# A change to a kernel

A Trainium2 kernel in Tile. Each change is traced through the code before it is run; then its result is given, and at the end why.

## The inputs

From the reference program:

~~~python
D_MODEL = 1024
BATCH = 1
SEQ = 256
DEPTH = 1
CTX_LEN = 256
GRID_W = 64
F_GROUPS = 4
F_GROUP_DIM = 128
F_DIM = F_GROUPS * F_GROUP_DIM
NQK_HEADS = 4
NV_HEADS = 8
DK = 128
DV = 128
QK_DIM = NQK_HEADS * DK
V_DIM = NV_HEADS * DV
QKV_DIM = 2 * QK_DIM + V_DIM
CONV_K = 3
CHUNK = 64
BETA_OFF = QKV_DIM
A_OFF = BETA_OFF + 2 * NV_HEADS
GDN_IN_COLS = A_OFF + 2 * NV_HEADS
Z_OFF = GDN_IN_COLS
F_OFF = Z_OFF + V_DIM
GA_OFF = F_OFF + F_DIM
GB_OFF = GA_OFF + D_MODEL
IN_COLS = GB_OFF + D_MODEL
N_EXPERTS = 32
TOP_K = 4
D_EXPERT = D_MODEL
SWIGLU_ALPHA = 1.702
SWIGLU_LIMIT = 7.0
MOE_BLOCK = 128
EPS = 1e-6
kernel_name = 'hybrid_fnet_gdn_moe_dit_block'
_drawn_inputs = setup_inputs
def setup_inputs(seed: int = 0) -> dict:
    key = jax.random.key(seed)
    ks = jax.random.split(key, 32)
    D = D_MODEL
    nrm = lambda k, shape, s: jax.random.normal(k, shape, jnp.float32) * s
    dt = jnp.exp(jax.random.uniform(ks[11], (DEPTH, 2, NV_HEADS), jnp.float32, math.log(1e-3), math.log(1e-1)))
    return {
        'x': nrm(ks[0], (BATCH, SEQ, D), 1.0),
        'c': nrm(ks[1], (BATCH, D), 1.0),
        'ctx': nrm(ks[2], (BATCH, CTX_LEN, D), 1.0),
        'c_ctx': nrm(ks[3], (D,), 1.0),
        'w_mod': nrm(ks[4], (DEPTH, D, 6 * D), 0.5 * D ** -0.5),
        'b_mod': nrm(ks[5], (DEPTH, 6 * D), 0.02),
        'norm1_g': 1.0 + nrm(ks[6], (DEPTH, D), 0.05),
        'norm2_g': 1.0 + nrm(ks[7], (DEPTH, D), 0.05),
        'w_in': nrm(ks[8], (DEPTH, D, IN_COLS), D ** -0.5),
        'conv_w': nrm(ks[9], (DEPTH, CONV_K, CONV_K, QKV_DIM), 1.0 / CONV_K),
        'a_log': jnp.log(jax.random.uniform(ks[10], (DEPTH, 2, NV_HEADS), jnp.float32, 1.0, 16.0)),
        'dt_bias': dt + jnp.log(-jnp.expm1(-dt)),
        'gdn_norm_g': 1.0 + nrm(ks[12], (DEPTH, DV), 0.05),
        'w_fourier_out': nrm(ks[13], (DEPTH, F_DIM, D), F_DIM ** -0.5),
        'w_gdn_out': nrm(ks[14], (DEPTH, V_DIM, D), V_DIM ** -0.5),
        'w_merge_out': nrm(ks[15], (DEPTH, D, D), D ** -0.5),
        'w_router': nrm(ks[16], (DEPTH, D, N_EXPERTS), D ** -0.5),
        'b_router': nrm(ks[17], (DEPTH, N_EXPERTS), 0.01),
        'w_gate': nrm(ks[18], (DEPTH, N_EXPERTS, D, D_EXPERT), D ** -0.5),
        'b_gate': nrm(ks[19], (DEPTH, N_EXPERTS, D_EXPERT), 0.01),
        'w_up': nrm(ks[20], (DEPTH, N_EXPERTS, D, D_EXPERT), D ** -0.5),
        'b_up': nrm(ks[21], (DEPTH, N_EXPERTS, D_EXPERT), 0.01),
        'w_down': nrm(ks[22], (DEPTH, N_EXPERTS, D_EXPERT, D), D_EXPERT ** -0.5),
        'b_down': nrm(ks[23], (DEPTH, N_EXPERTS, D), 0.01),
        'final_norm_g': 1.0 + nrm(ks[24], (D,), 0.05),
    }
def setup_inputs(seed=0):
    import zlib
    import numpy as np
    out = dict(_drawn_inputs(seed))
    spreads = {}
    factors = {'ctx': 4.506,
     'c_ctx': 5.917,
     'norm1_g': 3.125,
     'gdn_norm_g': 6.589,
     'b_router': 40.194,
     'b_gate': 64.0,
     'b_up': 64.0,
     'b_down': 64.0,
     'norm2_g': 6.104}
    for name, (base, spread) in spreads.items():
        noise = np.random.default_rng([zlib.crc32(name.encode()), seed]).standard_normal(out[name].shape)
        drawn = base * np.exp(spread * noise) if base else spread * noise
        out[name] = __import__('jax').numpy.asarray(drawn.astype(out[name].dtype))
    for name, factor in factors.items():
        out[name] = (out[name] * factor).astype(out[name].dtype)
    return out
~~~

## The kernel

This version passes the check below. Parts that the changes do not touch are left out, as marked.

~~~python
from contextlib import ExitStack
import numpy as np
import concourse.bass as bass
import concourse.tile as tile
from concourse import mybir
from concourse._compat import with_exitstack
F32 = mybir.dt.float32
U32 = mybir.dt.uint32
AF = mybir.ActivationFunctionType
ALU = mybir.AluOpType
AX = mybir.AxisListType
PSUM = bass.MemoryType.PSUM
D = 1024
EPS = 1e-6
DK = 128
NE = 32
CAP = 64
NPG = 16
KOFF, QOFF, VOFF, BOFF, ZOFF, FOFF, GAOFF, GBOFF = 512, 0, 1024, 2048, 2080, 3104, 3616, 4640
_C = {}
_o = 0
for _n, _w in (("ident", 128), ("mle", 128), ("mge", 128), ("mgt", 128), ("mlt", 128), ("par0", 128), ("par1", 128),
               ("cgt", 64), ("clt", 64), ("cle", 64), ("cge", 64), ("sel", 32), ("before", 128), ("ones", 128),
               ("iota", 64), ("cl", 1024), ("cc", 128), ("sc", 128)):
    _C[_n] = (_o, _w)
    _o += _w
NCST = _o
NEARLY = _C["cl"][0]
def _constants():
    a = np.zeros((128, NCST), np.float32)
    def put(n, v):
        o, w = _C[n]
        a[:, o:o + w] = v
    t = np.arange(128)[:, None]
    i = np.arange(128)[None, :]
    same = (t // 64) == (i // 64)
    put("ident", t == i)
    put("mle", same & (t <= i))
    put("mge", same & (t >= i))
    put("mgt", same & (t > i))
    put("mlt", same & (t < i))
    put("par0", np.broadcast_to(t < 64, (128, 128)))
    put("par1", np.broadcast_to(t >= 64, (128, 128)))
    j = np.arange(64)[None, :]
    tl = t % 64
    put("cgt", tl > j)
    put("clt", tl < j)
    put("cle", tl <= j)
    put("cge", tl >= j)
    put("sel", (t % 32) == np.arange(32)[None, :])
    put("before", t < i)
    put("ones", 1.0)
    put("iota", np.broadcast_to(j, (128, 64)))
    pos = np.arange(256)
    ang = 2.0 * np.pi * ((pos[:, None] * pos[None, :]) % 256) / 256.0
    cs = np.concatenate([np.cos(ang), np.sin(ang)], axis=1) / 16.0
    put("cl", cs.reshape(2, 128, 512).transpose(1, 0, 2).reshape(128, 1024))
    ang = 2.0 * np.pi * ((t * i) % 128) / 128.0
    put("cc", np.cos(ang) / np.sqrt(128.0))
    put("sc", -np.sin(ang) / np.sqrt(128.0))
    return a
@with_exitstack
def hybrid_block(es: ExitStack, tc: tile.TileContext, cst, x, c, ctx, c_ctx, w_mod, b_mod, norm1_g, norm2_g, w_in,
                 conv_w, a_log, dt_bias, gdn_norm_g, w_fourier_out, w_gdn_out, w_merge_out, w_router, b_router,
                 w_gate, b_gate, w_up, b_up, w_down, b_down, final_norm_g, out, dbg=None, upto=99):
    nc = tc.nc
    V, A, G, PE, SP = nc.vector, nc.scalar, nc.gpsimd, nc.tensor, nc.sync
    mm = PE.matmul
    cp = es.enter_context(tc.tile_pool(name="cp", bufs=1))
    pg = es.enter_context(tc.tile_pool(name="pg", bufs=NPG))
    t1 = es.enter_context(ExitStack())
    tmp = t1.enter_context(tc.tile_pool(name="tmp", bufs=2))
    ps = t1.enter_context(tc.tile_pool(name="ps", bufs=1, space=PSUM))
    _nb = {"pj": 2, "tp": 2, "sc": 4}
    def P(tag):
        return ps.tile([128, 512], F32, name="ps_" + tag, tag=tag, bufs=_nb[tag])
    def T(tag, bufs=2, n=512):
        return tmp.tile([128, n], F32, name=tag, tag=tag, bufs=bufs)
    def page(name):
        return pg.tile([128, 2048], F32, name=name, tag="pg")
    def load(src, name, eng=None):
        t_ = page(name)
        n = src.shape[1]
        (eng or SP).dma_start(out=t_.rearrange("p (a b) -> p a b", a=n), in_=src)
        return t_.rearrange("p (a b) -> p a b", a=n)
    def kview(w):
        return w.rearrange("(k p) n -> p k n", p=128)
    x0_pg = load(x[0].rearrange("(t p) d -> p t d", p=128), "x0_pg")
    ctx_pg = load(ctx[0].rearrange("(t p) d -> p t d", p=128), "ctx_pg")
    rows_a = T("vT", 2)[:, 0:128]
    rows_b = T("vT", 2)[0:56, 0:128]
    cw_rows = conv_w[0].rearrange("a b (j p) -> (a b j) p", p=128)
    A.dma_start(out=rows_b[16:24, :], in_=c[0].rearrange("(k p) -> k p", p=128))
    A.dma_start(out=rows_b[24:32, :], in_=c_ctx.rearrange("(k p) -> k p", p=128))
    A.dma_start(out=rows_b[32:40, :], in_=norm1_g[0].rearrange("(k p) -> k p", p=128))
    A.dma_start(out=rows_b[40:56, :], in_=b_mod[0, 0:2048].rearrange("(k p) -> k p", p=128))
    A.dma_start(out=rows_b[0:16, :], in_=cw_rows[128:144])
    cs = cp.tile([128, NEARLY], F32, name="cs")
    A.dma_start(out=cs, in_=cst[:, 0:NEARLY])
    A.dma_start(out=rows_a, in_=cw_rows[0:128])
    wm = [load(w_mod[0, k * 128:(k + 1) * 128, 0:2048].rearrange("p (a n) -> p a n", a=4), "wm") for k in range(8)]
    def C(n):
        o, w = _C[n]
        return cs[:, o:o + w]
    ident = C("ident")
    alog_b = cp.tile([128, 16], F32, name="alog_b")
    dtb_b = cp.tile([128, 16], F32, name="dtb_b")
    gng_b = cp.tile([128, 128], F32, name="gng_b")
    A.dma_start(out=alog_b, in_=a_log.rearrange("l d h -> l (d h)").broadcast_to([128, 16]))
    A.dma_start(out=dtb_b, in_=dt_bias.rearrange("l d h -> l (d h)").broadcast_to([128, 16]))
    A.dma_start(out=gng_b, in_=gdn_norm_g.broadcast_to([128, 128]))
    wba = cp.tile([128, 8, 32], F32, name="wba")
    A.dma_start(out=wba, in_=kview(w_in[0])[:, :, BOFF:BOFF + 32])
    wr = cp.tile([128, 8, 32], F32, name="wr")
    A.dma_start(out=wr, in_=kview(w_router[0]))
    def win(off, name):
        return [load(kview(w_in[0])[:, 4 * i:4 * i + 4, off:off + 512], name) for i in range(2)]
    colv = cp.tile([128, 184], F32, name="colv")
    p = P("tp")
    PE.transpose(p[:, 128:184], rows_b, ident[:56, :56])
    PE.transpose(p[:, 0:128], rows_a, ident)
    V.tensor_copy(colv, p[:, 0:184])
    def cw(tap, j):
        o = tap * 16 + j
        return colv[:, o:o + 1]
    scT = cp.tile([128, 8, 32], F32, name="scT")
    V.memset(scT, 0.0)
    A.activation(scT[:, :, 0:2], colv[:, 144:160].rearrange("p (s k) -> p k s", s=2), AF.Silu)
    pm = P("sc")
    for k in range(8):
        for j in range(4):
            mm(pm[32 * j:32 * j + 32, :], scT[:, k, :], wm[k][:, j, :], start=(k == 0), stop=(k == 7))
    mrow = T("mg", 3)
    A.copy(mrow, pm)
    pt = P("tp")
    for q in range(4):
        PE.transpose(pt[:, q * 128:(q + 1) * 128], mrow[:, q * 128:(q + 1) * 128], ident)
    sh1 = cp.tile([128, 8, 2], F32, name="sh1")
    a1 = cp.tile([128, 8, 2], F32, name="a1")
    ptv = pt.rearrange("p (cc w jj m) -> p w jj cc m", cc=4, w=2, jj=2)
    for w, dst in ((0, sh1), (1, a1)):
        V.tensor_tensor(out=dst.rearrange("p (jj cc) s -> p jj cc s", jj=2), in0=ptv[:, w, :, :, 0:2],
                        in1=colv[:, 168 + 8 * w:176 + 8 * w].rearrange("p (jj cc s) -> p jj cc s", jj=2, s=1).broadcast_to([128, 2, 4, 2]),
                        op=ALU.add)
    V.scalar_tensor_tensor(out=a1, in0=a1, scalar=1.0, in1=colv[:, 160:168].rearrange("p (k s) -> p k s", s=1).broadcast_to([128, 8, 2]),
                           op0=ALU.add, op1=ALU.mult)
    mh = cp.tile([128, 16], F32, name="mh")
    V.memset(mh, -0.5)
    ss = cp.tile([128, 4], F32, name="ss")
# ... lines 150 to 154 left out
    rstd = cp.tile([128, 4], F32, name="rstd")
    V.tensor_scalar(ss, ss, 1.0 / D, EPS, op0=ALU.mult, op1=ALU.add)
    G.tensor_tensor(out=rstd, in0=ss, in1=mh[:, 0:4], op=ALU.pow)
    xn = [page("xnc").rearrange("p (t d) -> p t d", t=2), page("xnx").rearrange("p (t d) -> p t d", t=2)]
# ... lines 159 to 161 left out
    uT = [page("uT0").rearrange("p (k t) -> p k t", k=4), page("uT1").rearrange("p (k t) -> p k t", k=4)]
    def u(k):
        return uT[k // 4][:, k % 4, :]
    for k in range(8):
        p = P("tp")
        for s in range(2):
            for t in range(2):
                PE.transpose(p[:, (2 * s + t) * 128:(2 * s + t + 1) * 128], xn[s][:, t, k * 128:(k + 1) * 128], ident)
        for s in range(2):
            m = 1 - s
            if k % 2 == 0:
                A.activation(u(k)[:, 256 * s:256 * s + 256], p[:, 256 * s:256 * s + 256], AF.Identity,
                             bias=sh1[:, k, m:m + 1], scale=a1[:, k, m:m + 1])
            else:
                V.tensor_scalar(u(k)[:, 256 * s:256 * s + 256], p[:, 256 * s:256 * s + 256], a1[:, k, m:m + 1],
                                sh1[:, k, m:m + 1], op0=ALU.mult, op1=ALU.add)
    if dbg:
        dbg("uT0", uT[0]); dbg("uT1", uT[1])
    if upto <= 1:
        return
    p = P("sc")
    for k in range(8):
        j = k % 4
        mm(p[32 * j:32 * j + 32, :], wba[:, k, :], u(k), start=(k < 4), stop=(k >= 4))
    bap = T("mg", 3)
    A.copy(bap, p)
    p = P("sc")
    for t in range(4):
        mm(p[:, t * 32:(t + 1) * 32], bap[:, t * 128:(t + 1) * 128], C("sel"), start=True, stop=True)
    ba = cp.tile([128, 4, 32], F32, name="ba")
    V.tensor_copy(ba, p[:, 0:128].rearrange("p (t n) -> p t n", t=4))
    def sm(name, *shape):
        return cp.tile([128, *shape], F32, name=name)
# ... lines 195 to 199 left out
    zz = sm("zz", 4, 16)
    V.tensor_tensor(out=zz, in0=ba[:, :, 16:32], in1=dtb_b.rearrange("p (o n) -> p o n", o=1).broadcast_to([128, 4, 16]), op=ALU.add)
    e1 = sm("e1", 4, 16)
    A.activation(e1, zz, AF.Abs)
    A.activation(e1, e1, AF.Exp, scale=-1.0)
# ... lines 205 to 207 left out
    A.activation(lnw, w1, AF.Ln)
    V.scalar_tensor_tensor(out=e1, in0=w1, scalar=-1.0, in1=e1, op0=ALU.add, op1=ALU.subtract)
    V.reciprocal(w1, w1)
    V.tensor_mul(e1, e1, w1)
    V.tensor_sub(lnw, lnw, e1)
    V.scalar_tensor_tensor(out=zz, in0=zz, scalar=0.0, in1=lnw, op0=ALU.max, op1=ALU.add)
    nea = sm("nea", 16)
    A.activation(nea, alog_b, AF.Exp)
    lg = sm("lg", 4, 16)
    V.scalar_tensor_tensor(out=lg, in0=zz, scalar=-1.0, in1=nea.rearrange("p (o n) -> p o n", o=1).broadcast_to([128, 4, 16]),
                           op0=ALU.mult, op1=ALU.mult)
    p = P("sc")
    for d in range(2):
        r = lg[:, :, 8 * d:8 * d + 8]
        mm(p[:, 32 * d:32 * d + 32], C("mle" if d == 0 else "mge"), r, start=True, stop=True)
        mm(p[:, 64 + 32 * d:96 + 32 * d], C("mgt" if d == 0 else "mlt"), r, start=True, stop=True)
        mm(p[:, 128 + 64 * d:192 + 64 * d], C("par0" if d == 0 else "par1"), lg, start=True, stop=True)
    ex = sm("ex", 256)
    A.activation(ex, p[:, 0:256], AF.Exp)
    egc = ex[:, 0:64].rearrange("p (d t h) -> p d t h", d=2, t=4)
    erest = ex[:, 64:128].rearrange("p (d t h) -> p d t h", d=2, t=4)
    ege = ex[:, 128:256].rearrange("p (q t n) -> p q t n", q=2, t=4)
    def conv(raw, has_ctx, j, dst):
        w_ = 512 if has_ctx else 256
        o = 256 if has_ctx else 0
        acc = T("acc", 3)
        A.activation(acc[:, :w_], raw[:, :w_], AF.Copy, scale=cw(4, j))
        def tap(ov, iv, wap):
            V.scalar_tensor_tensor(out=ov, in0=iv, scalar=wap, in1=ov, op0=ALU.mult, op1=ALU.add)
        if has_ctx:
            tap(acc[:, 1:256], raw[:, 0:255], cw(3, j))
# ... lines 239 to 241 left out
        for dr in (-1, 0, 1):
            for dc in (-1, 0, 1):
                if dr == 0 and dc == 0:
                    continue
                r0, r1 = max(0, -dr), min(4, 4 - dr)
# ... lines 247 to 251 left out
    for h in range(4):
        p = P("pj")
        for k in range(8):
            mm(p, wk[k // 4][:, k % 4, h * 128:(h + 1) * 128], u(k), start=(k == 0), stop=(k == 7))
        conv(p, True, 4 + h, kT[:, h, :])
    ktok = page("ktok").rearrange("p (t n) -> p t n", t=4)
    ssk = sm("ssk", 16)
    for t in range(4):
        p = P("tp")
        for h in range(4):
            PE.transpose(p[:, h * 128:(h + 1) * 128], kT[:, h, t * 128:(t + 1) * 128], ident)
        A.copy(ktok[:, t, :], p)
        sq = T("bv", 2, 1024)[:, 0:512]
        G.tensor_tensor(out=sq, in0=ktok[:, t, :], in1=ktok[:, t, :], op=ALU.mult)
        V.tensor_reduce(out=ssk[:, 4 * t:4 * t + 4], in_=sq.rearrange("p (h n) -> p h n", h=4), axis=AX.X, op=ALU.add)
# ... lines 267 to 274 left out
        V.tensor_tensor(out=bn[:, d].rearrange("p t (h o) -> p t h o", o=2),
                        in0=beta[:, :, 8 * d:8 * d + 8].rearrange("p t (h o) -> p t h o", o=2), in1=nkb, op=ALU.mult)
        V.tensor_tensor(out=bn2[:, d].rearrange("p t (h o) -> p t h o", o=2),
                        in0=bn[:, d].rearrange("p t (h o) -> p t h o", o=2), in1=nkb, op=ALU.mult)
    V.scalar_tensor_tensor(out=cf, in0=bn2, scalar=-1.0, in1=egc, op0=ALU.mult, op1=ALU.mult)
# ... lines 280 to 288 left out
    if dbg:
        dbg("kT", kT); dbg("lg", lg); dbg("beta", beta); dbg("nk", nk); dbg("ex", ex); dbg("mix", mix)
    def bc3(ap, a, b):
        return ap.rearrange("p (o n) -> p o n", o=1).broadcast_to([128, a, b])
    kkm = page("kkm").rearrange("p (d m n) -> p d m n", d=2, n=64)
    for t2 in range(2):
# ... lines 295 to 301 left out
        for d in range(2):
            V.tensor_tensor(out=kkm[:, d, 8 * t2:8 * t2 + 8, :], in0=p.rearrange("p (m n) -> p m n", n=64),
                            in1=bc3(C("cgt" if d == 0 else "clt"), 8, 64), op=ALU.mult)
    def decay(t, d, lhs, col):
        r = T("rr", 2)
        G.tensor_tensor(out=r.rearrange("p (h n) -> p h n", h=8),
                        in0=lg[:, t, 8 * d:8 * d + 8].rearrange("p (h o) -> p h o", o=1).broadcast_to([128, 8, 64]),
                        in1=bc3(C(col), 8, 64), op=ALU.mult)
        e = P("sc")
        mm(e, C(lhs), r, start=True, stop=True)
        dd = T("ye", 2)
        A.activation(dd, e, AF.Exp)
        return dd.rearrange("p (g o n) -> p g o n", g=4, o=2)
# ... lines 315 to 353 left out
        V.tensor_tensor(out=qm.rearrange("p (m n) -> p m n", n=64), in0=p.rearrange("p (m n) -> p m n", n=64),
                        in1=bc3(C("cle" if d == 0 else "cge"), 8, 64), op=ALU.mult)
# ... lines 356 to 451 left out
    A.dma_start(out=dft, in_=cst[:, NEARLY:NCST])
# ... lines 453 to 471 left out
    S = None
    for s in range(2):
        for n in range(4):
# ... lines 475 to 478 left out
            R = [slice(64 * hf[d], 64 * hf[d] + 64) for d in range(2)]
# ... lines 480 to 484 left out
            Sn = None if last else tmp.tile([128, 2, 1024], F32, name="S", tag="S", bufs=2)
            for g in range(2):
# ... lines 487 to 512 left out
                if not last:
                    for d in range(2):
# ... lines 515 to 519 left out
                        if first:
                            A.copy(Sn[:, d, 512 * g:512 * g + 512], p)
                        else:
                            for hl in range(4):
                                h = 4 * g + hl
                                V.scalar_tensor_tensor(out=Sn[:, d, h * 128:h * 128 + 128], in0=S[:, d, h * 128:h * 128 + 128],
                                                       scalar=ege[:, hf[d], ti[d], 8 * d + h:8 * d + h + 1], in1=p[:, hl * 128:hl * 128 + 128],
                                                       op0=ALU.mult, op1=ALU.add)
                if s == 1:
                    p = P("sc")
                    for hl in range(4):
                        h = 4 * g + hl
                        for d in range(2):
                            mm(p[R[d], hl * 128:hl * 128 + 128], qk[R[d], d, ch[d] // 2, h, :], ysb[R[d], hl * 128:hl * 128 + 128], start=True, stop=True)
                    isb = T("isb", 2)
                    A.copy(isb, p)
                    p = P("sc")
                    for kl in range(2):
                        kh = 2 * g + kl
                        for d in range(2):
                            o = (ti[d] - 2) * 128 + 64 * hf[d]
                            mm(p[R[d], 256 * kl:256 * kl + 256], qT[:, kh, o:o + 64], S[:, d, kh * 256:kh * 256 + 256], start=True, stop=True)
                    for hl in range(4):
                        h = 4 * g + hl
                        V.scalar_tensor_tensor(out=o_st[n // 2][:, n % 2, h * 128:h * 128 + 128], in0=p[:, hl * 128:hl * 128 + 128],
                                               scalar=mix[:, 3, st, h:h + 1], in1=isb[:, hl * 128:hl * 128 + 128], op0=ALU.mult, op1=ALU.add)
            S = Sn
            if dbg and st == 3:
                dbg("S4", S)
    if upto <= 5:
        return
    gab = [page("gab0").rearrange("p (j t) -> p j t", j=4), page("gab1").rearrange("p (j t) -> p j t", j=4)]
    for g in range(2):
        wga = win(GAOFF + 512 * g, "wga")
        wgb = win(GBOFF + 512 * g, "wgb")
        for j in range(4):
            p = P("pj")
            for b, w in enumerate((wga, wgb)):
                for k in range(8):
                    mm(p[:, 256 * b:256 * b + 256], w[k // 4][:, k % 4, j * 128:(j + 1) * 128], u(k)[:, 256:512], start=(k == 0), stop=(k == 7))
            A.activation(gab[g][:, j, :], p, AF.Sigmoid)
    mrow2 = []
    for b in range(2):
# ... lines 563 to 566 left out
        A.dma_start(out=br[0:128:32, :], in_=b_mod[0, o:o + 2048].rearrange("(j n) -> j n", j=4))
# ... lines 568 to 571 left out
        mr = T("isb", 2)
        V.tensor_tensor(out=mr, in0=pm, in1=br, op=ALU.add)
        mrow2.append(mr)
    mod_a = page("mod_a").rearrange("p (a n) -> p a n", a=2)
# ... lines 576 to 580 left out
    n2b = T("bv", 2, 1024)
    A.dma_start(out=n2b, in_=norm2_g.broadcast_to([128, 1024]))
    V.scalar_tensor_tensor(out=a2b, in0=a2b, scalar=1.0, in1=n2b, op0=ALU.add, op1=ALU.mult)
    if dbg:
        dbg("mod_a", mod_a); dbg("mod_b", mod_b)
    oo = page("oo").rearrange("p (t v) -> p t v", t=2)
    ms = sm("ms", 2, 8)
    for t in range(2):
        for hh in range(2):
            r = slice(64 * hh, 64 * hh + 64)
            nf, nb = 2 * t + hh, 3 - 2 * t - hh
            V.tensor_tensor(out=oo[r, t, :], in0=o_st[nf // 2][r, nf % 2, :], in1=o_st[nb // 2][r, nb % 2, :], op=ALU.add)
        for h in range(8):
            junk = T("bv", 2, 1024)
            A.activation(junk[:, 0:128], oo[:, t, h * 128:(h + 1) * 128], AF.Square, accum_out=ms[:, t, h:h + 1])
    V.scalar_tensor_tensor(out=ms.rearrange("p t (h o) -> p (t h) o", o=2), in0=ms.rearrange("p t (h o) -> p (t h) o", o=2), scalar=1.0 / DK,
                           in1=epsn.rearrange("p t (h o) -> p (t h) o", o=1).broadcast_to([128, 8, 2]), op0=ALU.mult, op1=ALU.add)
    G.tensor_tensor(out=ms.rearrange("p t h -> p (t h)"), in0=ms.rearrange("p t h -> p (t h)"), in1=mh, op=ALU.pow)
    if dbg:
        dbg("oo", oo)
    ybT = page("ybT").rearrange("p (k t) -> p k t", k=8)
    for t in range(2):
# ... lines 603 to 605 left out
        for hq in range(2):
            p = P("tp")
            for hl in range(4):
                h = 4 * hq + hl
                PE.transpose(p[:, hl * 128:(hl + 1) * 128], oo[:, t, h * 128:(h + 1) * 128], ident)
            A.copy(ybT[:, 4 * hq:4 * hq + 4, t * 128:(t + 1) * 128], p.rearrange("p (k n) -> p k n", k=4))
    wfo = [load(kview(w_fourier_out[0])[:, 2 * i:2 * i + 2, :], "wfo") for i in range(2)]
    wgo = [load(kview(w_gdn_out[0])[:, 2 * i:2 * i + 2, :], "wgo") for i in range(4)]
    mT = page("mT").rearrange("p (k t) -> p k t", k=8)
    for j in range(8):
# ... lines 616 to 621 left out
        V.tensor_tensor(out=mg, in0=p, in1=gab[j // 4][:, j % 4, :], op=ALU.mult)
        G.tensor_tensor(out=mT[:, j, :], in0=mg[:, 0:256], in1=mg[:, 256:512], op=ALU.add)
    wmo = [load(kview(w_merge_out[0])[:, 2 * i:2 * i + 2, :], "wmo") for i in range(4)]
    x_pg = load(x[0].rearrange("(t p) d -> p t d", p=128), "x_pg")
    ss2 = sm("ss2", 2)
    for t in range(2):
        for g in range(2):
# ... lines 629 to 632 left out
            V.tensor_tensor(out=mg, in0=p, in1=g1b[:, 512 * g:512 * g + 512], op=ALU.mult)
            V.tensor_tensor(out=x_pg[:, t, 512 * g:512 * g + 512], in0=x_pg[:, t, 512 * g:512 * g + 512], in1=mg, op=ALU.add)
    if dbg:
        dbg("x1", x_pg)
    h2 = page("h2").rearrange("p (t d) -> p t d", t=2)
    for t in range(2):
        junk = T("bv", 2, 1024)
        A.activation(junk, x_pg[:, t, :], AF.Square, accum_out=ss2[:, t:t + 1])
        V.tensor_scalar(ss2[:, t:t + 1], ss2[:, t:t + 1], 1.0 / D, EPS, op0=ALU.mult, op1=ALU.add)
        G.tensor_tensor(out=ss2[:, t:t + 1], in0=ss2[:, t:t + 1], in1=mh[:, 0:1], op=ALU.pow)
        V.scalar_tensor_tensor(out=h2[:, t, :], in0=x_pg[:, t, :], scalar=ss2[:, t:t + 1], in1=a2b, op0=ALU.mult, op1=ALU.mult)
        V.tensor_tensor(out=h2[:, t, :], in0=h2[:, t, :], in1=sh2b, op=ALU.add)
    h2T = page("h2T").rearrange("p (k t) -> p k t", k=8)
    for t in range(2):
        for kq in range(2):
            p = P("tp")
            for kl in range(4):
                PE.transpose(p[:, kl * 128:(kl + 1) * 128], h2[:, t, (4 * kq + kl) * 128:(4 * kq + kl + 1) * 128], ident)
            A.copy(h2T[:, 4 * kq:4 * kq + 4, t * 128:(t + 1) * 128], p.rearrange("p (k n) -> p k n", k=4))
    p = P("sc")
    for k in range(8):
        j = k % 4
        mm(p[32 * j:32 * j + 32, 0:256], wr[:, k, :], h2T[:, k, :], start=(k < 4), stop=(k >= 4))
    lp = T("mg", 3)
    A.copy(lp[:, 0:256], p[:, 0:256])
    p = P("sc")
    for t in range(2):
        mm(p[:, t * 32:(t + 1) * 32], lp[:, t * 128:(t + 1) * 128], C("sel"), start=True, stop=True)
    brb = sm("brb", 32)
    A.dma_start(out=brb, in_=b_router.broadcast_to([128, 32]))
    lo = sm("lo", 2, 32)
    V.tensor_tensor(out=lo, in0=p[:, 0:64].rearrange("p (t n) -> p t n", t=2), in1=bc3(brb, 2, 32), op=ALU.add)
    m8 = sm("m8", 2, 8)
    ix = cp.tile([128, 2, 8], U32, name="ix")
    ixf = sm("ixf", 2, 8)
    et = sm("et", 2, 4)
    sw = sm("sw", 2)
    msk = sm("msk", 2, 32)
    wt = sm("wt", 2, 32)
    nmx = sm("nmx", 2)
    hot = sm("hot", 4, 32)
    hw = sm("hw", 4, 32)
    iota = C("iota")
    for t in range(2):
        V.max(m8[:, t, :], lo[:, t, :])
        V.max_index(ix[:, t, :], m8[:, t, :], lo[:, t, :])
        V.tensor_copy(ixf[:, t, :], ix[:, t, :])
        V.tensor_scalar_mul(nmx[:, t:t + 1], m8[:, t, 0:1], -1.0)
        A.activation(et[:, t, :], m8[:, t, 0:4], AF.Exp, bias=nmx[:, t:t + 1], accum_out=sw[:, t:t + 1])
        V.reciprocal(sw[:, t:t + 1], sw[:, t:t + 1])
        V.tensor_scalar_mul(et[:, t, :], et[:, t, :], sw[:, t:t + 1])
        V.tensor_tensor(out=hot, in0=bc3(iota[:, 0:32], 4, 32), in1=ixf[:, t, 0:4].rearrange("p (h o) -> p h o", o=1).broadcast_to([128, 4, 32]),
                        op=ALU.is_equal)
        V.tensor_tensor(out=hw, in0=hot, in1=et[:, t, :].rearrange("p (h o) -> p h o", o=1).broadcast_to([128, 4, 32]), op=ALU.mult)
        V.tensor_reduce(out=msk[:, t, :], in_=hot.rearrange("p q e -> p e q"), axis=AX.X, op=ALU.add)
        V.tensor_reduce(out=wt[:, t, :], in_=hw.rearrange("p q e -> p e q"), axis=AX.X, op=ALU.add)
    p = P("sc")
    mm(p[:, 0:32], C("before"), msk[:, 0, :], start=True, stop=True)
    mm(p[:, 32:64], C("before"), msk[:, 1, :], start=True, stop=False)
    mm(p[:, 32:64], C("ones"), msk[:, 0, :], start=False, stop=True)
    posm = sm("posm", 2, 32)
    V.scalar_tensor_tensor(out=posm, in0=p[:, 0:64].rearrange("p (t n) -> p t n", t=2), scalar=1.0, in1=msk, op0=ALU.add, op1=ALU.mult)
    V.tensor_scalar_add(posm, posm, -1.0)
    if dbg:
        dbg("h2", h2); dbg("lo", lo); dbg("wt", wt); dbg("posm", posm)
    if upto <= 6:
        return
    t1.close()
    tmp = es.enter_context(tc.tile_pool(name="tmp2", bufs=2, reuse_waits="tile"))
    ps2 = es.enter_context(tc.tile_pool(name="ps2", bufs=1, space=PSUM, reuse_waits="tile"))
    _nb2 = {"gu": 3, "dn": 1, "tp": 2, "st": 2}
    def Q(tag):
        return ps2.tile([128, 512], F32, name="ps_" + tag, tag=tag, bufs=_nb2[tag])
    bias = tmp.tile([96, 1024], F32, name="bias", bufs=1)
    A.dma_start(out=bias[0:32, :], in_=b_gate[0])
    A.dma_start(out=bias[32:64, :], in_=b_up[0])
    A.dma_start(out=bias[64:96, :], in_=b_down[0])
    fng = tmp.tile([128, 1024], F32, name="fng", bufs=1)
    A.dma_start(out=fng, in_=final_norm_g.rearrange("(o n) -> o n", o=1).broadcast_to([128, 1024]))
    acc = page("acc").rearrange("p (t d) -> p t d", t=2)
    wpad = T("oh", 2)
    V.memset(wpad, 0.0)
    wpv = wpad.rearrange("p (t n) -> p t n", n=128)
    for t in range(2):
        V.tensor_copy(wpv[:, t, 64:96], wt[:, t, :])
    p = Q("tp")
    for t in range(2):
        PE.transpose(p[:, t * 128:(t + 1) * 128], wpv[:, t, :], ident)
    wT0 = T("ow", 2)
    A.copy(wT0[:, 0:256], p[:, 0:256])
    for t in range(2):
        for g in range(2):
            p = Q("st")
            mm(p, wT0[64:96, t * 128:(t + 1) * 128], bias[64:96, 512 * g:512 * g + 512], start=True, stop=True)
            V.tensor_copy(acc[:, t, 512 * g:512 * g + 512], p)
    def prep(j):
        oh = T("oh", 2)
        ohv = oh[:, 0:256].rearrange("p (t e n) -> p t e n", t=2, e=2)
        V.tensor_tensor(out=ohv, in0=iota.rearrange("p (a b n) -> p a b n", a=1, b=1).broadcast_to([128, 2, 2, 64]),
                        in1=posm[:, :, 2 * j:2 * j + 2].rearrange("p t (e o) -> p t e o", o=1).broadcast_to([128, 2, 2, 64]), op=ALU.is_equal)
        ow = T("ow", 2)
        owv = ow[:, 0:512].rearrange("p (t e b n) -> p t e b n", t=2, e=2, b=2)
        for b in range(2):
            G.tensor_tensor(out=owv[:, :, :, b, :], in0=ohv,
                            in1=wt[:, :, 2 * j:2 * j + 2].rearrange("p t (e o) -> p t e o", o=1).broadcast_to([128, 2, 2, 64]), op=ALU.mult)
        xg = T("xg", 2, 1024).rearrange("p (k n) -> p k n", k=8)
        for kq in range(2):
            p = Q("tp")
            for kl in range(4):
                k = 4 * kq + kl
                for t in range(2):
                    mm(p[:, kl * 128:(kl + 1) * 128], h2[:, t, k * 128:(k + 1) * 128], oh[:, 128 * t:128 * t + 128], start=(t == 0), stop=(t == 1))
            A.copy(xg[:, 4 * kq:4 * kq + 4, :], p.rearrange("p (k n) -> p k n", k=4))
        wT = T("wT", 2).rearrange("p (e n) -> p e n", e=2)
        p = Q("tp")
        for e in range(2):
            for t in range(2):
                PE.transpose(p[:, (2 * e + t) * 128:(2 * e + t + 1) * 128], ow[:, 256 * t + 128 * e:256 * t + 128 * e + 128], ident)
        A.copy(wT, p.rearrange("p (e n) -> p e n", e=2))
        return xg, wT
    def wload(w, e, name):
        return [load(kview(w[0, e])[:, 2 * i:2 * i + 2, :], name) for i in range(4)]
    def gate_up(e, xg):
        el = e % 2
        wg = wload(w_gate, e, "wg")
        wu = wload(w_up, e, "wu")
        pp = []
        for b, w in enumerate((wg, wu)):
            p = Q("gu")
            oneh = ident[32 * b:32 * b + 32, 32 * b + e:32 * b + e + 1].broadcast_to([32, 64])
            for g in range(2):
                mm(p[64 * g:64 * g + 64, :], oneh, bias[32 * b:32 * b + 32, 512 * g:512 * g + 512], start=True, stop=False)
            for k in range(8):
                for g in range(2):
                    mm(p[64 * g:64 * g + 64, :], xg[:, k, 64 * el:64 * el + 64], w[k // 2][:, k % 2, 512 * g:512 * g + 512],
                       start=False, stop=(k == 7))
            pp.append(p)
        gt = T("gt", 2)
        V.tensor_scalar_min(gt, pp[0], 7.0)
        sg = T("sg", 2)
        A.activation(sg, gt, AF.Sigmoid, scale=1.702)
        up = T("up", 2)
        V.tensor_scalar(up, pp[1], 7.0, -7.0, op0=ALU.min, op1=ALU.max)
        V.scalar_tensor_tensor(out=up, in0=up, scalar=1.0, in1=gt, op0=ALU.add, op1=ALU.mult)
        G.tensor_tensor(out=up, in0=up, in1=sg, op=ALU.mult)
        p = Q("tp")
        for q in range(4):
            PE.transpose(p[:, q * 128:(q + 1) * 128], up[:, q * 128:(q + 1) * 128], ident)
        aT = T("aT", 2).rearrange("p (q n) -> p q n", q=4)
        A.copy(aT, p.rearrange("p (q n) -> p q n", q=4))
        return aT
    def down(e, aT, wT):
        wd = wload(w_down, e, "wd")
        p = Q("dn")
        for f in range(8):
            for g in range(2):
                mm(p[64 * g:64 * g + 64, :], aT[:, f % 4, 64 * (f // 4):64 * (f // 4) + 64], wd[f // 2][:, f % 2, 512 * g:512 * g + 512],
                   start=(f == 0), stop=(f == 7))
        ys = T("ys", 2)
        A.copy(ys, p)
        for g in range(2):
            for t in range(2):
                p = Q("st")
                mm(p, wT[64 * g:64 * g + 64, e % 2, t * 128:(t + 1) * 128], ys[64 * g:64 * g + 64, :], start=True, stop=True)
                V.tensor_tensor(out=acc[:, t, 512 * g:512 * g + 512], in0=acc[:, t, 512 * g:512 * g + 512], in1=p, op=ALU.add)
    cur = prep(0)
    for e in range(NE):
        if e % 2 == 0 and e > 0:
            cur = nxt
        aT = gate_up(e, cur[0])
        if e % 2 == 1 and e + 1 < NE:
            nxt = prep((e + 1) // 2)
        down(e, aT, cur[1])
    ssf = sm("ssf", 2)
    for t in range(2):
        V.tensor_tensor(out=acc[:, t, :], in0=acc[:, t, :], in1=g2b, op=ALU.mult)
        V.tensor_tensor(out=acc[:, t, :], in0=acc[:, t, :], in1=x_pg[:, t, :], op=ALU.add)
        junk = T("xg", 2, 1024)
        A.activation(junk, acc[:, t, :], AF.Square, accum_out=ssf[:, t:t + 1])
        V.tensor_scalar(ssf[:, t:t + 1], ssf[:, t:t + 1], 1.0 / D, EPS, op0=ALU.mult, op1=ALU.add)
        G.tensor_tensor(out=ssf[:, t:t + 1], in0=ssf[:, t:t + 1], in1=mh[:, 0:1], op=ALU.pow)
        V.scalar_tensor_tensor(out=acc[:, t, :], in0=acc[:, t, :], scalar=ssf[:, t:t + 1], in1=fng, op0=ALU.mult, op1=ALU.mult)
        SP.dma_start(out=out[0, t * 128:(t + 1) * 128, :], in_=acc[:, t, :])
_INS = ['x', 'c', 'ctx', 'c_ctx', 'w_mod', 'b_mod', 'norm1_g', 'norm2_g', 'w_in', 'conv_w', 'a_log', 'dt_bias', 'gdn_norm_g',
        'w_fourier_out', 'w_gdn_out', 'w_merge_out', 'w_router', 'b_router', 'w_gate', 'b_gate', 'w_up', 'b_up', 'w_down', 'b_down',
        'final_norm_g']
_OUTS = [((1, 256, 1024), 'float32')]
def kernel(**inputs):
    import numpy as _np
    import concourse.bacc as _bacc
    import concourse.tile as _tile
    from concourse import mybir as _mybir
    from concourse.bass_utils import run_bass_kernel_spmd as _run
    nc = _bacc.Bacc("TRN2", target_bir_lowering=False, num_devices=1)
    arrays, args = {}, []
    for name in ['cst'] + _INS:
        a = _np.ascontiguousarray(_constants() if name == 'cst' else inputs[name])
        arrays[f"in_{name}_dram"] = a
        args.append(nc.dram_tensor(f"in_{name}_dram", a.shape, _mybir.dt.from_np(a.dtype), kind="ExternalInput").ap())
    for i, (shape, dtype) in enumerate(_OUTS):
        dt = _mybir.dt.from_np(_np.dtype(dtype))
        args.append(nc.dram_tensor(f"out_{i}_dram", shape, dt, kind="ExternalOutput").ap())
    with _tile.TileContext(nc) as tc:
        hybrid_block(tc, *args)
    r = _run(nc, [arrays], core_ids=[0])
    got = tuple(r.results[0][f"out_{i}_dram"] for i in range(len(_OUTS)))
    return got[0]
~~~

## The check

Each version is built for the chip and then run in the instruction-level simulator with its race detector on. The run must end, and the outputs must be finite and agree with the reference within bounds. A version can fail by a data race, a semaphore race, a deadlock, NaN or inf, wrong values, a read of memory that it has not written, or a refusal by the build. The simulator fills memory that was never written with NaN and refuses most reads of bytes that still belong to an earlier tile. Tile gives a tile its slot at its first write; tiles of one tag take their slots in the order in which the code first writes them, while other ready work may be reordered; a deadlock over slots is found when the kernel is built. The race detector takes semaphore waits and drains, with what follows from them, as order. Queue order serves between TensorE's matmuls and transposes, except in the row-tile case below; on another engine it does not order a compute instruction's write after an earlier compute instruction's read, whatever the distance. It also counts as data races, when nothing orders them, two engines on one PSUM bank and 32-partition quadrant, reads included; two matmuls from different row tiles of one tiling mode into one bank and quadrant; and two Pool instructions in which different Q7 cores both read or both write the same 16 partitions, the cores being counted from each operand's start partition. A wait on an engine's compute instruction covers its earlier compute instructions. Most reads of SBUF or PSUM bytes last written under another tensor's name are refused, padding included.

## Change 1, to the kernel above

~~~diff
--- before.py
+++ after.py
@@ -6,6 +6,7 @@
 from concourse._compat import with_exitstack
 F32 = mybir.dt.float32
 U32 = mybir.dt.uint32
+I32 = mybir.dt.int32
 AF = mybir.ActivationFunctionType
 ALU = mybir.AluOpType
 AX = mybir.AxisListType
@@ -15,13 +16,15 @@
 DK = 128
 NE = 32
 CAP = 64
+NOV = 15
+OVAT = 15
 NPG = 16
 KOFF, QOFF, VOFF, BOFF, ZOFF, FOFF, GAOFF, GBOFF = 512, 0, 1024, 2048, 2080, 3104, 3616, 4640
 _C = {}
 _o = 0
 for _n, _w in (("ident", 128), ("mle", 128), ("mge", 128), ("mgt", 128), ("mlt", 128), ("par0", 128), ("par1", 128),
                ("cgt", 64), ("clt", 64), ("cle", 64), ("cge", 64), ("sel", 32), ("before", 128), ("ones", 128),
-               ("iota", 64), ("cl", 1024), ("cc", 128), ("sc", 128)):
+               ("iota", 64), ("pid", 1), ("cl", 1024), ("cc", 128), ("sc", 128)):
     _C[_n] = (_o, _w)
     _o += _w
 NCST = _o
@@ -51,6 +54,7 @@
     put("before", t < i)
     put("ones", 1.0)
     put("iota", np.broadcast_to(j, (128, 64)))
+    put("pid", t % 32)
     pos = np.arange(256)
     ang = 2.0 * np.pi * ((pos[:, None] * pos[None, :]) % 256) / 256.0
     cs = np.concatenate([np.cos(ang), np.sin(ang)], axis=1) / 16.0
@@ -725,47 +729,81 @@
             p = Q("st")
             mm(p, wT0[64:96, t * 128:(t + 1) * 128], bias[64:96, 512 * g:512 * g + 512], start=True, stop=True)
             V.tensor_copy(acc[:, t, 512 * g:512 * g + 512], p)
-    def prep(j):
+    p = Q("tp")
+    mm(p[0:32, 0:128], msk[:, 0, :], C("ones"), start=True, stop=False)
+    mm(p[0:32, 0:128], msk[:, 1, :], C("ones"), start=False, stop=True)
+    nvT = T("oh", 2)[0:32, 0:128]
+    V.tensor_single_scalar(nvT, p[0:32, 0:128], CAP + 0.5, ALU.is_gt)
+    for b in range(2, 256 // CAP):
+        V.scalar_tensor_tensor(out=nvT, in0=p[0:32, 0:128], scalar=CAP * b + 0.5, in1=nvT, op0=ALU.is_gt, op1=ALU.add)
+    p = Q("tp")
+    mm(p[:, 0:32], nvT, C("before")[0:32, 0:32], start=True, stop=True)
+    mm(p[:, 32:64], nvT, ident[0:32, 0:32], start=True, stop=True)
+    mm(p[:, 64:65], nvT, C("ones")[0:32, 0:1], start=True, stop=True)
+    nv = sm("nv", 65)
+    V.tensor_copy(nv, p[:, 0:65])
+    nov_i = cp.tile([128, 1], I32, name="nov_i")
+    V.tensor_copy(nov_i, nv[:, 64:65])
+    sel = T("gt", 2)[:, 0:NOV * 32].rearrange("p (i e) -> p i e", e=32)
+    sb_ = T("sg", 2)[:, 0:NOV * 32].rearrange("p (i e) -> p i e", e=32)
+    it_b = iota[:, 0:NOV].rearrange("p (i o) -> p i o", o=1).broadcast_to([128, NOV, 32])
+    V.tensor_tensor(out=sb_, in0=it_b, in1=bc3(nv[:, 0:32], NOV, 32), op=ALU.subtract)
+    V.tensor_tensor(out=sel, in0=sb_, in1=bc3(nv[:, 32:64], NOV, 32), op=ALU.is_lt)
+    V.scalar_tensor_tensor(out=sel, in0=sb_, scalar=0.0, in1=sel, op0=ALU.is_ge, op1=ALU.mult)
+    ov_b, ov_e = sm("ov_b", NOV), sm("ov_e", NOV)
+    V.scalar_tensor_tensor(out=sb_, in0=sb_, scalar=1.0, in1=sel, op0=ALU.add, op1=ALU.mult)
+    V.tensor_reduce(out=ov_b, in_=sb_, axis=AX.X, op=ALU.add)
+    V.tensor_tensor(out=sb_, in0=sel, in1=bc3(iota[:, 0:32], NOV, 32), op=ALU.mult)
+    V.tensor_reduce(out=ov_e, in_=sb_, axis=AX.X, op=ALU.add)
+    ov_ei = cp.tile([128, NOV], I32, name="ov_ei")
+    V.tensor_copy(ov_ei, ov_e)
+    ov_h, ov_p, ov_w = sm("ov_h", NOV), sm("ov_p", NOV, 2), sm("ov_w", NOV, 2)
+    V.tensor_scalar(ov_h, ov_e, C("pid"), None, op0=ALU.is_equal)
+    for t in range(2):
+        V.tensor_tensor(out=sb_, in0=sel, in1=bc3(posm[:, t, :], NOV, 32), op=ALU.mult)
+        V.tensor_reduce(out=ov_p[:, :, t], in_=sb_, axis=AX.X, op=ALU.add)
+        V.scalar_tensor_tensor(out=ov_p[:, :, t], in0=ov_b, scalar=-float(CAP), in1=ov_p[:, :, t], op0=ALU.mult, op1=ALU.add)
+        V.tensor_tensor(out=sb_, in0=sel, in1=bc3(wt[:, t, :], NOV, 32), op=ALU.mult)
+        V.tensor_reduce(out=ov_w[:, :, t], in_=sb_, axis=AX.X, op=ALU.add)
+    def prep(pos, wgt, ne):
+        n = 64 * ne
         oh = T("oh", 2)
-        ohv = oh[:, 0:256].rearrange("p (t e n) -> p t e n", t=2, e=2)
-        V.tensor_tensor(out=ohv, in0=iota.rearrange("p (a b n) -> p a b n", a=1, b=1).broadcast_to([128, 2, 2, 64]),
-                        in1=posm[:, :, 2 * j:2 * j + 2].rearrange("p t (e o) -> p t e o", o=1).broadcast_to([128, 2, 2, 64]), op=ALU.is_equal)
+        ohv = oh[:, 0:2 * n].rearrange("p (t e n) -> p t e n", t=2, e=ne)
+        V.tensor_tensor(out=ohv, in0=iota.rearrange("p (a b n) -> p a b n", a=1, b=1).broadcast_to([128, 2, ne, 64]),
+                        in1=pos.rearrange("p t (e o) -> p t e o", o=1).broadcast_to([128, 2, ne, 64]), op=ALU.is_equal)
         ow = T("ow", 2)
-        owv = ow[:, 0:512].rearrange("p (t e b n) -> p t e b n", t=2, e=2, b=2)
+        owv = ow[:, 0:4 * n].rearrange("p (t e b n) -> p t e b n", t=2, e=ne, b=2)
         for b in range(2):
             G.tensor_tensor(out=owv[:, :, :, b, :], in0=ohv,
-                            in1=wt[:, :, 2 * j:2 * j + 2].rearrange("p t (e o) -> p t e o", o=1).broadcast_to([128, 2, 2, 64]), op=ALU.mult)
-        xg = T("xg", 2, 1024).rearrange("p (k n) -> p k n", k=8)
+                            in1=wgt.rearrange("p t (e o) -> p t e o", o=1).broadcast_to([128, 2, ne, 64]), op=ALU.mult)
+        xg = T("xg", 2, 1024)[:, 0:8 * n].rearrange("p (k n) -> p k n", k=8)
         for kq in range(2):
             p = Q("tp")
             for kl in range(4):
                 k = 4 * kq + kl
                 for t in range(2):
-                    mm(p[:, kl * 128:(kl + 1) * 128], h2[:, t, k * 128:(k + 1) * 128], oh[:, 128 * t:128 * t + 128], start=(t == 0), stop=(t == 1))
-            A.copy(xg[:, 4 * kq:4 * kq + 4, :], p.rearrange("p (k n) -> p k n", k=4))
-        wT = T("wT", 2).rearrange("p (e n) -> p e n", e=2)
+                    mm(p[:, kl * n:(kl + 1) * n], h2[:, t, k * 128:(k + 1) * 128], oh[:, n * t:n * t + n], start=(t == 0), stop=(t == 1))
+            A.copy(xg[:, 4 * kq:4 * kq + 4, :], p[:, 0:4 * n].rearrange("p (k n) -> p k n", k=4))
+        wT = T("wT", 2)[:, 0:256 * ne].rearrange("p (e n) -> p e n", e=ne)
         p = Q("tp")
-        for e in range(2):
+        for e in range(ne):
             for t in range(2):
-                PE.transpose(p[:, (2 * e + t) * 128:(2 * e + t + 1) * 128], ow[:, 256 * t + 128 * e:256 * t + 128 * e + 128], ident)
-        A.copy(wT, p.rearrange("p (e n) -> p e n", e=2))
+                PE.transpose(p[:, (2 * e + t) * 128:(2 * e + t + 1) * 128], ow[:, 2 * n * t + 128 * e:2 * n * t + 128 * e + 128], ident)
+        A.copy(wT, p[:, 0:256 * ne].rearrange("p (e n) -> p e n", e=ne))
         return xg, wT
     def wload(w, e, name):
         return [load(kview(w[0, e])[:, 2 * i:2 * i + 2, :], name) for i in range(4)]
-    def gate_up(e, xg):
-        el = e % 2
-        wg = wload(w_gate, e, "wg")
-        wu = wload(w_up, e, "wu")
+    def gate_up(wgu, xg, oneh):
         pp = []
-        for b, w in enumerate((wg, wu)):
+        for b in range(2):
             p = Q("gu")
-            oneh = ident[32 * b:32 * b + 32, 32 * b + e:32 * b + e + 1].broadcast_to([32, 64])
+            r = slice(32 * b, 32 * b + 32)
             for g in range(2):
-                mm(p[64 * g:64 * g + 64, :], oneh, bias[32 * b:32 * b + 32, 512 * g:512 * g + 512], start=True, stop=False)
+                mm(p[64 * g:64 * g + 64, :], oneh[b], bias[r, 512 * g:512 * g + 512], start=True, stop=False)
             for k in range(8):
+                w = wgu(b, k)
                 for g in range(2):
-                    mm(p[64 * g:64 * g + 64, :], xg[:, k, 64 * el:64 * el + 64], w[k // 2][:, k % 2, 512 * g:512 * g + 512],
-                       start=False, stop=(k == 7))
+                    mm(p[64 * g:64 * g + 64, :], xg[:, k, :], w[:, 512 * g:512 * g + 512], start=False, stop=(k == 7))
             pp.append(p)
         gt = T("gt", 2)
         V.tensor_scalar_min(gt, pp[0], 7.0)
@@ -781,28 +819,54 @@
         aT = T("aT", 2).rearrange("p (q n) -> p q n", q=4)
         A.copy(aT, p.rearrange("p (q n) -> p q n", q=4))
         return aT
-    def down(e, aT, wT):
-        wd = wload(w_down, e, "wd")
+    def down(wd, aT, wT):
         p = Q("dn")
         for f in range(8):
+            w = wd(f)
             for g in range(2):
-                mm(p[64 * g:64 * g + 64, :], aT[:, f % 4, 64 * (f // 4):64 * (f // 4) + 64], wd[f // 2][:, f % 2, 512 * g:512 * g + 512],
+                mm(p[64 * g:64 * g + 64, :], aT[:, f % 4, 64 * (f // 4):64 * (f // 4) + 64], w[:, 512 * g:512 * g + 512],
                    start=(f == 0), stop=(f == 7))
         ys = T("ys", 2)
         A.copy(ys, p)
         for g in range(2):
             for t in range(2):
                 p = Q("st")
-                mm(p, wT[64 * g:64 * g + 64, e % 2, t * 128:(t + 1) * 128], ys[64 * g:64 * g + 64, :], start=True, stop=True)
+                mm(p, wT[64 * g:64 * g + 64, t * 128:(t + 1) * 128], ys[64 * g:64 * g + 64, :], start=True, stop=True)
                 V.tensor_tensor(out=acc[:, t, 512 * g:512 * g + 512], in0=acc[:, t, 512 * g:512 * g + 512], in1=p, op=ALU.add)
-    cur = prep(0)
+    def further_blocks():
+        n_ov = nc.values_load(nov_i[0:1, 0:1], min_val=0, max_val=NOV)
+        with tc.For_i(0, n_ov) as i:
+            e = nc.values_load(ov_ei[0:1, bass.ds(i, 1)], engines=[mybir.EngineType.SP], min_val=0, max_val=NE - 1)
+            cur_ = T("cur", 1, 5)
+            V.tensor_copy(cur_[:, 0:2], ov_p[:, bass.ds(i, 1), :].rearrange("p o t -> p (o t)"))
+            V.tensor_copy(cur_[:, 2:4], ov_w[:, bass.ds(i, 1), :].rearrange("p o t -> p (o t)"))
+            V.tensor_copy(cur_[:, 4:5], ov_h[:, bass.ds(i, 1)])
+            def wchunk(w, k):
+                t_ = T("xg", 2, 1024)
+                SP.dma_start(out=t_, in_=w[0, bass.ds(e, 1), k * 128:(k + 1) * 128, :].rearrange("o p n -> p (o n)"))
+                return t_
+            xg, wT = prep(cur_[:, 0:2].rearrange("p (t e) -> p t e", e=1), cur_[:, 2:4].rearrange("p (t e) -> p t e", e=1), 1)
+            oneh = [cur_[32 * b:32 * b + 32, 4:5].broadcast_to([32, 64]) for b in range(2)]
+            xs = T("ys", 2).rearrange("p (k n) -> p k n", k=8)
+            V.tensor_copy(xs, xg)
+            aT = gate_up(lambda b, k: wchunk((w_gate, w_up)[b], k), xs, oneh)
+            down(lambda f: wchunk(w_down, f), aT, wT[:, 0, :])
+    def pair(j):
+        return prep(posm[:, :, 2 * j:2 * j + 2], wt[:, :, 2 * j:2 * j + 2], 2)
+    nxt = pair(0)
     for e in range(NE):
-        if e % 2 == 0 and e > 0:
+        if e % 2 == 0:
             cur = nxt
-        aT = gate_up(e, cur[0])
-        if e % 2 == 1 and e + 1 < NE:
-            nxt = prep((e + 1) // 2)
-        down(e, aT, cur[1])
+        wgu = [wload(w_gate, e, "wg"), wload(w_up, e, "wu")]
+        wd = wload(w_down, e, "wd")
+        el = e % 2
+        oneh = [ident[32 * b:32 * b + 32, 32 * b + e:32 * b + e + 1].broadcast_to([32, 64]) for b in range(2)]
+        aT = gate_up(lambda b, k: wgu[b][k // 2][:, k % 2, :], cur[0][:, :, 64 * el:64 * el + 64], oneh)
+        if el == 1 and e + 1 < NE:
+            nxt = pair((e + 1) // 2)
+        down(lambda f: wd[f // 2][:, f % 2, :], aT, cur[1][:, el, :])
+        if e == OVAT:
+            further_blocks()
     ssf = sm("ssf", 2)
     for t in range(2):
         V.tensor_tensor(out=acc[:, t, :], in0=acc[:, t, :], in1=g2b, op=ALU.mult)
~~~

### Trace

1. Hunks, in order.
   - `I32`, `NOV = 15` and `OVAT = 15` are added.
   - `_C` gains `("pid", 1)` before `cl`. `put("pid", t % 32)` fills it, so `cs` grows one column and `NEARLY`/`NCST` move by one.
   - After the `acc` seed: two `tp` banks, `nvT` (tag `oh`), `nv`, `nov_i`, `sel` (tag `gt`), `sb_` (tag `sg`), and `ov_b/e/ei/h/p/w` in `cp`.
   - `prep(pos, wgt, ne)` is parametrised with `n = 64*ne`.
   - `gate_up` and `down` take weights through callables.
   - `further_blocks` adds a runtime `tc.For_i` with tag `cur` (1 slot), weight chunks under `xg`, and `xs` under `ys`.
   - The main loop loads `wd` before `gate_up` and calls `further_blocks()` after `down` at e=15.

2. Constants. Widths up to `iota` sum to 896+256+32+128+128+64 = 1504, so `NEARLY` = 1505. `NCST - NEARLY` stays 1024+128+128 = 1280. The `dft` load uses the same symbols. Its tile and its readers are left out, but its width is unchanged.

3. Block counts. `msk[:, t, :]` is K=128, M=32, and `ones` gives N=128. The output is `p[0:32, 0:128]`, start then stop, so every column holds the expert's count. `is_gt` 64.5, then `range(2, 4)` gives 128.5 and 192.5. The result is ceil(c/64)-1 for c of 1 to 256, and 0 for c=0. The scalar_tensor_tensor ops have one PSUM input and one SBUF input, both at partition 0, which is legal on VectorE.

4. Second bank. Three matmuls, each `start=True, stop=True`, write columns 0:32, 32:64 and 64:65. Each start clears the bank's bits but not its data, as the Trainium skill's PSUM page states. None accumulates afterwards, so the earlier columns survive. All have K=32 from partition 0, so they use one row tile. `before[0:32,0:32]` is t<i, an exclusive prefix. `nv` reads `p[:, 0:65]`, all written.

5. Is 15 enough? An extra block costs at least 65 assignments for the first, 129 for two and 193 for three. The cheapest rate is 64.33 each, and 1024/64.33 is 15.9, so at most 15. The bound holds for any routing.

6. Slot tables. `sb_ = i - prefix`; `sel` is 1 where 0 <= sb_ < nv. Then `(sb_+1)*sel` sums to a block number from 1, and `sel*iota` sums to the expert. For an unselected token `posm` is -1, giving -1-64b, which never matches iota. For a token at 70 with b=1 the value is 6, which matches. A token at 64..127 matches nothing in the main pass, whose iota ends at 63, so nothing is counted twice. `ov_h` compares `ov_e` with t%32, so partitions 0:32 and 32:64 both hold the one-hot that `oneh[b]` needs. Every column of each `ov_` tile is written before the loop.

7. `prep` with ne=2: n=128, `oh[:, 128t:128t+128]`, `ow` offset 256t+128e, output `kl*128`. All equal the old numbers. With ne=1: n=64, `ohv` covers 0:128 and `owv` covers 0:256 ordered t, b, n. The transpose reads 128t..128t+128, all written. `p[:, 0:256]` is written by four groups of 64 columns, each group closed before the next starts. `wT` is `[:, 0:256]` viewed as e=1, and `wT[:, 0, :]` is [128,256]. Row 64b+n holds the weight of slot n, as `down` reads it.

8. Does the `xg` tag run out? It has two slots. At e=15 `nxt = pair(8)` writes one, and it is read only in `gate_up` of e=16, after the loop. Pair 7's slot is free after `gate_up` of e=15. In the loop, `prep` takes that slot, and `V.tensor_copy(xs, xg)` is its last read. `wchunk` for b=0, k=0 then needs a slot. Slots come from a free pool, so it gets the one just released, not pair 8's. Chunk k=1 waits only for the two matmuls of chunk 0. The chain runs through 16 gate/up chunks and 8 down chunks on one slot without a cycle. Had `xg` been passed directly to `gate_up`, it would have held that slot; the copy into `xs` closes this.

9. Other tags in the loop.
   - `ys`: `xs` takes one slot and `ys` in `down` the other; down(15)'s tile is finished.
   - `wT`: pair 8 holds one; pair 7's last read is in down(15), issued before the loop, so the other is free.
   - `oh`, `ow`, `gt`, `sg`, `up` and `aT` hold nothing live across the loop.
   - PSUM: `gu` needs two of three, `tp` two, `dn` one, `st` two. No bank is added.

10. Pages. Each expert now asks for 4+4+4 before `gate_up`. At least `h2`, `x_pg`, `acc` and the page of `g2b` stay live; 16-4 = 12 if only those do. Were fewer free, could it block? `wd` comes last in tag order, and the gate matmuls do not read it, so `wg` pages would be freed first. No cycle.

11. Ordering around the loop. `cur_` has one slot; its readers are PE, Pool and DVE, and its next write is in the next trip. The back edge is a full drain and barrier, so the rewrite is ordered. `acc` is accumulated by VectorE in every place, under semaphores made by the framework. `cur_`, `xs` and the chunks are written in each trip before they are read, under the same name.

12. Dynamic operands. `n_ov` is loaded for all engines and `e` for SP only, where the weight DMAs are issued. `i` reaches 14 at most, within 15 columns; `e` is at most 31. The slices `ov_p[:, ds(i,1), :]` keep dim 0 as partitions. Each chunk DMA is [128,1024], 128 contiguous rows of 4 KiB, far below the descriptor limit. The Trainium skill does not say how `values_load` takes a runtime column offset or whether `For_i` has a default step; those remain build risks.

13. Matmuls in the loop: `oneh[b]` is [32,64] from partition 32b against `bias` at 32b, matching row tiles. Then K=128 matmuls use `xs[:, k, :]` (M=64) and N=512. The shapes agree. `aT` and `down` keep their indices, with weight rows k*128.. equal to the `kview` blocks.

14. Space. `cp` grows by roughly 0.8 KiB and `cur` adds 20 bytes before padding. The total cannot be formed because many tiles are left out.

15. Weighing. No printed line shows a missing write, a cycle or a wrong index. The riskiest new access is the `xg` chunk write beside live `nxt`; `V.tensor_copy(xs, xg)` closes it by freeing the other slot. Remaining risk lies in the runtime loop's builder behaviour and in space. The forecast is a pass.

Verdict before the run: it passes the check (chance of passing: 72 in 100).

### Result

The version deadlocked.

~~~text
DeadlockException: Deadlock detected!
Tile xg_5010 (needed by I-4979, BassTileLoopBlock from kernel.py::838) is waiting for a slot of tag 'xg' (without tag= or offset=, a tile's tag is its name) of pool 'tmp2' (bufs=2); only 1 of that tag's slots is held (by xg_4906), but this control-flow block can't start until as many are free as its body uses.
Tile wg_5278 (needed by I-5279, InstDMACopy from kernel.py::88) is waiting for a slot of tag 'pg' of pool 'pg' (bufs=16); all of that tag's slots are held by acc_2876, h2_2767, mod_b_2474, wd_5186, wd_5188, wd_5190, wd_5192, wg_5170, wg_5172, wg_5174, wg_5176, wu_5178, wu_5180, wu_5182, wu_5184, x_pg_2716.
If the tiles on a line above must be live at the same time, raise bufs= for their tag or give some of them another tag.
  line 899, in kernel: with _tile.TileContext(nc) as tc:
~~~

## Trying a fix

The first line says that the loop block cannot start while one of the two `xg` slots is held by `xg_4906`. At e=15, `nxt = pair(8)` writes an `xg` tile before `further_blocks()`, and only `gate_up` of e=16, after the loop, reads it. The loop body uses both slots: `prep` takes one and the 24 `wchunk` calls rotate over them. The block needs both free at its start, so reuse inside the body cannot help. The `pg` line follows: e=16's 12 pages plus `acc`, `h2`, `mod_b` and `x_pg` make 16, and e=16 waits behind the block. The change set this off by placing the loop between `pair(8)` and its reader. A repair must leave no `xg` tile live across the loop. Moving this one `pair` call after it needs no SBUF, unlike a new chunk tag.

~~~diff
--- before.py
+++ after.py
@@ -863,9 +863,10 @@
         oneh = [ident[32 * b:32 * b + 32, 32 * b + e:32 * b + e + 1].broadcast_to([32, 64]) for b in range(2)]
         aT = gate_up(lambda b, k: wgu[b][k // 2][:, k % 2, :], cur[0][:, :, 64 * el:64 * el + 64], oneh)
-        if el == 1 and e + 1 < NE:
+        if el == 1 and e + 1 < NE and e != OVAT:
             nxt = pair((e + 1) // 2)
         down(lambda f: wd[f // 2][:, f % 2, :], aT, cur[1][:, el, :])
         if e == OVAT:
             further_blocks()
+            nxt = pair((e + 1) // 2)
     ssf = sm("ssf", 2)
     for t in range(2):
~~~

Pair 7's last readers, `gate_up` and `down` of e=15, precede the loop, so both `xg` and both `wT` slots become free for it. `pair(8)` then runs before e=16 reads it, and no tile is added. The body takes no new `pg` page, so the page queue should drain. The remaining risk is a second fault inside the runtime loop, such as its dynamic slices or a race, which the deadlock hid. A pass is likelier. Chance of passing: 80 in 100.

The patched version passed the check.

The run confirms the cure; the patched version was not run on a chip. Two readings are false. "only `gate_up` of e=16" omits e=17, which also reads `cur[0]`. "must leave no `xg` tile live": with chunks under another tag, the body would need one `xg` slot, which is free; that version was not run. `pair(8)` can no longer overlap `down` of e=15 or the loop, and the moved call suits only an odd `OVAT` below 31.

## Why change 1 failed

The rule comes from the message: for a tag whose live tiles its body does not use, as `xg` here, a control-flow block needs, at its start, as many free slots as its body uses. A slot that the body frees later does not count. Before the change all of this code was unrolled, so each `xg` tile waited only for its own slot, and `prep` could run one pair ahead with two.

On a chip. The build stops while the instructions are being ordered, so no program exists and nothing reaches a chip.

The trace in hindsight. The forecast of a pass was wrong. Step 8 reached the right place and closed it falsely: it argued that "The chain runs through 16 gate/up chunks and 8 down chunks on one slot without a cycle". That assumed slots are only handed out tile by tile inside a runtime loop, as in unrolled code, with no need for free slots at the block's start. Nothing in the step checked how a `tc.For_i` block acquires them.

Step 8 also said that pair 8 is read only at e=16; `cur` serves e=17 too. Step 10's "No cycle" left out that expert 17's loads need expert 16's pages, whose release can depend on the loop. Step 15 then named the copy into `xs` as the closing line; it frees a slot within the body but none at its entry. The patched version keeps that copy and passes, because the held tile is written after the loop.

To carry over. When a control-flow block, such as a runtime loop, is placed between the write and the last read of a tile, compare, per tag, the slots its body uses with those free while that tile is live. Per the message the block needs them all at entry, for a tag whose live tiles its body does not use, so reuse inside the body does not help.
